# A change to a kernel

A Trainium2 kernel in Tile for eight cores. Each change is traced through the code before it is run; then its result is given, and at the end why.

## The inputs

From the reference program:

~~~python
D_MODEL = 1024
BATCH = 1
SEQ = 1024
DEPTH = 1
CHUNK = 64
Q_BLOCK = 128
N_HEADS_ATTN = 8
HEAD_DIM = 64
V_HEAD_DIM = 2 * HEAD_DIM
QK_WIDTH = N_HEADS_ATTN * 2 * HEAD_DIM
ATTN_WIDTH = N_HEADS_ATTN * V_HEAD_DIM
POOL_WINDOWS = (2, 4, 8, 16)
N_POOL_GROUPS = len(POOL_WINDOWS)
POOL_WIDTH = D_MODEL
POOL_GROUP_WIDTH = POOL_WIDTH // N_POOL_GROUPS
N_BRANCHES = 2
IN_WIDTH = 2 * QK_WIDTH + ATTN_WIDTH + POOL_WIDTH + N_BRANCHES * D_MODEL
D_FF = 4 * D_MODEL
NUM_BUCKETS = 32
MAX_DISTANCE = 128
NORM_EPS = 1e-6
SUBLN_EPS = 1e-5
NEG_INF = -1e30
kernel_name = "chunk_causal_diffattn_pool_gated_hybrid"
_drawn_inputs = setup_float32
def setup_float32(seed: int = 0) -> dict:
    key = jax.random.key(0)
    ks = jax.random.split(key, 20)
    f32 = jnp.float32
    nrm = lambda k, shape, s: jax.random.normal(k, shape, f32) * s
    return {
        "x": nrm(ks[0], (BATCH, SEQ, D_MODEL), 1.0),
        "ln_mix_g": 1.0 + nrm(ks[1], (DEPTH, D_MODEL), 0.02),
        "w_in": nrm(ks[2], (DEPTH, D_MODEL, IN_WIDTH), D_MODEL ** -0.5),
        "rel_bias_table": nrm(ks[3], (NUM_BUCKETS, N_HEADS_ATTN), 0.5),
        "lambda_q1": nrm(ks[4], (DEPTH, HEAD_DIM), 0.1),
        "lambda_k1": nrm(ks[5], (DEPTH, HEAD_DIM), 0.1),
        "lambda_q2": nrm(ks[6], (DEPTH, HEAD_DIM), 0.1),
        "lambda_k2": nrm(ks[7], (DEPTH, HEAD_DIM), 0.1),
        "subln_g": 1.0 + nrm(ks[8], (DEPTH, V_HEAD_DIM), 0.02),
        "w_proj_attn": nrm(ks[9], (DEPTH, ATTN_WIDTH, D_MODEL), ATTN_WIDTH ** -0.5),
        "w_pool_grp": nrm(ks[10], (DEPTH, N_POOL_GROUPS, POOL_GROUP_WIDTH, POOL_GROUP_WIDTH), POOL_GROUP_WIDTH ** -0.5),
        "pool_scale": 1.0 + nrm(ks[11], (DEPTH, POOL_WIDTH), 0.02),
        "w_proj_pool": nrm(ks[12], (DEPTH, POOL_WIDTH, D_MODEL), POOL_WIDTH ** -0.5),
        "w_out": nrm(ks[13], (DEPTH, D_MODEL, D_MODEL), D_MODEL ** -0.5),
        "ln_mlp_g": 1.0 + nrm(ks[14], (DEPTH, D_MODEL), 0.02),
        "w_mlp_up": nrm(ks[15], (DEPTH, D_MODEL, D_FF), D_MODEL ** -0.5),
        "w_mlp_down": nrm(ks[16], (DEPTH, D_FF, D_MODEL), D_FF ** -0.5),
        "ln_final_g": 1.0 + nrm(ks[17], (D_MODEL,), 0.02),
    }
def setup_float32(seed=0):
    import zlib
    import numpy as np
    out = dict(_drawn_inputs(seed))
    spreads = {}
    factors = {'ln_mix_g': 2.938,
     'lambda_k1': 4.504,
     'lambda_q2': 4.8,
     'subln_g': 53.491,
     'pool_scale': 17.472,
     'ln_mlp_g': 10.74,
     'ln_final_g': 8.198}
    for name, (base, spread) in spreads.items():
        noise = np.random.default_rng([zlib.crc32(name.encode()), seed]).standard_normal(out[name].shape)
        drawn = base * np.exp(spread * noise) if base else spread * noise
        out[name] = __import__('jax').numpy.asarray(drawn.astype(out[name].dtype))
    for name, factor in factors.items():
        out[name] = (out[name] * factor).astype(out[name].dtype)
    return out
def setup_inputs():
    return {k: jnp.asarray(v).astype(jnp.bfloat16) for k, v in setup_float32(0).items()}
~~~

## The kernel

This version passes the check below.

~~~python
import math
import numpy as np
import ml_dtypes
from concourse import mybir, bass
from concourse.libnrt import PhysicalAddress, get_dma_mask_from_physical, logical_to_physical_core_id
from concourse.kernels.custom_comms.operand import DstId, remote_transfer
BF = mybir.dt.bfloat16
F32 = mybir.dt.float32
ALU = mybir.AluOpType
ACTF = mybir.ActivationFunctionType
AX = mybir.AxisListType
GR = [list(range(8))]
P = 128
EPS = 1e-6
SUB_EPS = 1e-5
LAM_INIT = 0.8 - 0.6 * math.exp(-0.3 * 0)
def input_shard_spec():
    c = ("core_a", "core_b", "hbm")
    return {"rel_bias_table": (None, c)}
def _bucket(rel):
    nb, max_exact = 16, 8
    out = []
    for r in rel:
        n = abs(int(r))
        b = nb if r > 0 else 0
        if n < max_exact:
            out.append(b + n)
        else:
            v = np.log(np.float32(n) / np.float32(max_exact)) / np.float32(math.log(128 / max_exact)) * np.float32(nb - max_exact)
            out.append(b + min(max_exact + int(np.float32(v)), nb - 1))
    return out
def _onehot():
    rel = [n - 255 for n in range(384)]
    m = np.zeros((32, 384), np.float32)
    for n, b in enumerate(_bucket(rel)):
        m[b, n] += 1.0
        m[15, n] -= 1.0
    return m
def _band():
    t = np.zeros((8, 128, 4, 128), np.float32)
    tp, tt = np.meshgrid(np.arange(128), np.arange(128), indexing="ij")
    eye = np.eye(128, dtype=np.float32)
    for c in range(8):
        w = (2, 4, 8, 16)[c // 2]
        inside = (tt - tp >= 0) & (tt - tp < w)
        t[c, :, 0] = inside / w - eye
        t[c, :, 1] = (tt + 128 - tp < w) / w
        first = inside / np.minimum(tt + 1, w) - eye
        hi = first.astype(ml_dtypes.bfloat16).astype(np.float32)
        t[c, :, 2] = hi
        t[c, :, 3] = first - hi
    return t.reshape(8 * 128, 512).astype(ml_dtypes.bfloat16)
def _cores(arm):
    lg = arm.logical
    me = lg % 8
    node4 = arm.node_id_4 & 1
    phys = [logical_to_physical_core_id(lg - me + r, node4, trn_type="TRN2") for r in range(8)]
    return me, phys
def _a2a(tc, cc, sem, src, dst):
    for arm in tc.SwitchCoreId([mybir.EngineType.Pool], n=256):
        me, phys = _cores(arm)
        masks = [get_dma_mask_from_physical(phys[me], phys[r]) for r in range(8)]
        taken, tr = 0, []
        for r in sorted(range(8), key=lambda r: bin(masks[r]).count("1")):
            free = masks[r] & ~taken
            eng = [e for e in range(16) if free >> e & 1][:2]
            m = sum(1 << e for e in eng)
            taken |= m
            pa = PhysicalAddress.from_phys(phys[r])
            tr.append(remote_transfer(dst_ids=[DstId(rid=pa.rid, pnc=pa.pnc)], dma_engine_mask=m,
                                      remote_sem=cc.sems[sem].sem, src=src[:, r, :], dst=dst[:, me, :]))
        cc.remote_dma_fused(tr)
    cc.wait_inc(cc.sems[sem], 16, acquire=[dst[:]])
def _send0(tc, cc, sem, src, dst, waits=()):
    for arm in tc.SwitchCoreId([mybir.EngineType.Pool], n=256):
        me, phys = _cores(arm)
        m = get_dma_mask_from_physical(phys[me], phys[0])
        eng = [e for e in range(16) if m >> e & 1][:8]
        pa = PhysicalAddress.from_phys(phys[0])
        cc.remote_dma_fused([remote_transfer(dst_ids=[DstId(rid=pa.rid, pnc=pa.pnc)],
                                             dma_engine_mask=sum(1 << e for e in eng),
                                             remote_sem=cc.sems[sem].sem, src=src, dst=dst(me))])
        if me == 0:
            for k, t in waits:
                cc.wait_inc(cc.sems[k], 64, acquire=[t[:]])
def kernel(tc, ins, outs):
    nc = tc.nc
    out = outs[0]
    V, S, G, T, SP = nc.vector, nc.scalar, nc.gpsimd, nc.tensor, nc.sync
    ident_d = nc.inline_tensor(np.eye(128).astype(ml_dtypes.bfloat16), name="c_ident")
    flip_d = nc.inline_tensor(np.ascontiguousarray(np.eye(128)[::-1]).astype(ml_dtypes.bfloat16), name="c_flip")
    oh_d = nc.inline_tensor(_onehot().astype(ml_dtypes.bfloat16), name="c_onehot")
    band_d = nc.inline_tensor(_band(), name="c_band")
    x_d = ins["x"][0]
    win_d = ins["w_in"][0].rearrange("(k p) (s c) -> p k s c", p=P, s=6)
    with tc.sbuf_pool(name="keep", bufs=1) as kp, \
         tc.sbuf_pool(name="wts", bufs=13) as wp, \
         tc.sbuf_pool(name="work", bufs=2) as wk, \
         tc.psum_pool(name="ps", bufs=2) as pp, \
         nc.allow_non_contiguous_dma(reason="small strided loads"), \
         nc.allow_low_precision(reason="bf16 operands"), \
         tc.manual_schedule():
        early = tc.sbuf_pool(name="early", bufs=1, side="right")
        ep = early.__enter__()
        xt = [ep.tile([P, 1024], BF, name=f"x{i}") for i in range(8)]
        win = [ep.tile([P, 8, P], BF, name=f"win{s}") for s in range(4)]
        wg = ep.tile([P, 8, 256], BF, name="wg")
        ident = kp.tile([P, P], BF, name="ident")
        flip = kp.tile([P, P], BF, name="flip")
        g1 = kp.tile([P, 8], BF, name="g1")
        tab = kp.tile([32, 1], BF, name="tab")
        oh = ep.tile([32, 384], BF, name="oh")
        for i in range(4):
            SP.dma_start(out=xt[i][:], in_=x_d[i * P:(i + 1) * P, :])
        G.dma_start(out=ident[:], in_=ident_d[:, :])
        G.dma_start(out=tab[:], in_=ins["rel_bias_table"][:, :])
        G.dma_start(out=oh[:], in_=oh_d[:, :])
        G.dma_start(out=g1[:], in_=ins["ln_mix_g"][0].rearrange("(k p) -> p k", p=P))
        G.dma_start(out=flip[:], in_=flip_d[:, :])
        pid = SP.partition_id()
        for s in range(3):
            SP.dma_start(out=win[s][:], in_=win_d[:, :, s, bass.ds(pid * P, P)])
        for i in range(4, 8):
            SP.dma_start(out=xt[i][:], in_=x_d[i * P:(i + 1) * P, :])
        warm = kp.tile([P, 512], BF, name="warm")
        V.memset(warm[:], 0.0)
        one = kp.tile([P, 1], F32, name="one")
        V.memset(one[:], 1.0)
        S.activation(out=one[:], in_=one[:], func=ACTF.Exp)
        def heat(n, cols=512):
            wps = pp.tile([P, 512], F32, name="mm")
            for _ in range(n):
                T.matmul(out=wps[:, :cols], lhsT=warm[:, 0:P], rhs=warm[:, :cols], start=True, stop=True)
        heat(8)
        bsb = kp.tile([1, 384], BF, name="bsb")
        hank = kp.tile([P, 256], BF, name="hank")
        bv = bsb[0:1, :]
        hsrc = bass.AP(tensor=bv.tensor, offset=bv.offset, ap=[[bv.ap[0][0], 1], [1, P], [1, 256]])
        def ld_hank():
            bps = pp.tile([P, 384], F32, name="mm")
            T.matmul(out=bps[0:1, :], lhsT=tab[:], rhs=oh[:], start=True, stop=True)
            S.copy(out=bsb[:], in_=bps[0:1, :])
            SP.dma_start(out=hank[:], in_=hsrc)
        mhalf = kp.tile([P, 1], F32, name="mhalf")
        V.memset(mhalf[:], -0.5)
        qz = ep.tile([P, 2, 1024], BF, name="qz")
        V.memset(qz[64:128, 0, :], 0.0)
        V.memset(qz[0:64, 1, :], 0.0)
        hT = ep.tile([P, 8, 1024], BF, name="hT")
        kT = ep.tile([P, 1024], BF, name="kT")
        vt = ep.tile([P, 8, P], BF, name="vt")
        ut = ep.tile([P, 8, P], BF, name="ut")
        ssq = kp.tile([P, 8], F32, name="ssq")
        ms = kp.tile([P, 8], F32, name="ms")
        rs = kp.tile([P, 8], F32, name="rs")
        sqa = wk.tile([P, 1024], BF, name="p0")
        sqv = wk.tile([P, 1024], BF, name="p1")
        def stats(i, act):
            if act:
                S.activation(out=sqa[:], in_=xt[i][:], func=ACTF.Square, accum_out=ssq[:, i:i + 1])
            else:
                V.scalar_tensor_tensor(out=sqv[:], in0=xt[i][:], scalar=1.0, in1=xt[i][:], op0=ALU.mult, op1=ALU.mult, accum_out=ssq[:, i:i + 1])
        def rstd(i):
            V.tensor_scalar(out=ms[:, i:i + 1], in0=ssq[:, i:i + 1], scalar1=1.0 / 1024, scalar2=EPS, op0=ALU.mult, op1=ALU.add)
            G.tensor_tensor(out=rs[:, i:i + 1], in0=ms[:, i:i + 1], in1=mhalf[:], op=ALU.pow)
        def scale_x(i):
            V.tensor_scalar(out=xt[i][:], in0=xt[i][:], scalar1=rs[:, i:i + 1], scalar2=None, op0=ALU.mult)
        def trans(i, act):
            tp = pp.tile([P, 8, P], BF, name="tp")
            for k in range(8):
                T.transpose(out=tp[:, k, :], in_=xt[i][:, k * P:(k + 1) * P], identity=ident[:])
            if act:
                S.copy(out=hT[:, :, i * P:(i + 1) * P], in_=tp[:])
            else:
                V.tensor_copy(out=hT[:, :, i * P:(i + 1) * P], in_=tp[:])
        def fold(eng, w, c):
            eng.tensor_tensor(out=w[:], in0=w[:], in1=g1[:].unsqueeze(2).to_broadcast([P, 8, c]), op=ALU.mult)
        def pj(w, n):
            ps = pp.tile([P, 512], F32, name="mm")
            for k in range(8):
                T.matmul(out=ps[:], lhsT=w[:, k, :], rhs=hT[:, k, n * 512:(n + 1) * 512], start=(k == 0), stop=(k == 7))
            return ps
        def pj_q(n):
            sl = slice(n * 512, (n + 1) * 512)
            ps = pj(win[0], n)
            S.mul(out=qz[0:64, 0, sl], in_=ps[0:64, :], mul=0.125)
            S.mul(out=qz[64:128, 1, sl], in_=ps[64:128, :], mul=0.125)
        def pj_k(n):
            ps = pj(win[1], n)
            S.copy(out=kT[:, n * 512:(n + 1) * 512], in_=ps[:])
        def pj_tok(w, dst, n):
            ps = pp.tile([P, 4, P], F32, name="mm")
            for b in range(4):
                t0 = (n * 4 + b) * P
                for k in range(8):
                    T.matmul(out=ps[:, b, :], lhsT=hT[:, k, t0:t0 + P], rhs=w[:, k, :], start=(k == 0), stop=(k == 7))
            V.tensor_copy(out=dst[:, n * 4:(n + 1) * 4, :], in_=ps[:])
        stats(0, True)
        stats(1, False)
        rstd(0)
        rstd(1)
        scale_x(0)
        stats(2, True)
        scale_x(1)
        stats(3, True)
        rstd(2)
        trans(0, False)
        scale_x(2)
        ld_hank()
        lamv = ep.tile([P, 4, 64], BF, name="lamv")
        for j, n in enumerate(("lambda_q1", "lambda_k1", "lambda_q2", "lambda_k2")):
            SP.dma_start(out=lamv[:, j, :], in_=ins[n][0].partition_broadcast(P))
        gsub = kp.tile([P, 1], BF, name="gsub")
        SP.dma_start(out=gsub[:], in_=ins["subln_g"][0].rearrange("(p o) -> p o", o=1))
        SP.dma_start(out=win[3][:], in_=win_d[:, :, 3, bass.ds(pid * P, P)])
        SP.dma_start(out=wg[:], in_=ins["w_in"][0].rearrange("(k p) c -> p k c", p=P)[:, :, bass.ds(pid * 256 + 4096, 256)])
        band = ep.tile([P, 4, P], BF, name="band")
        SP.dma_start(out=band[:], in_=band_d[bass.ds(pid * P, P), :].rearrange("p (a t) -> p a t", a=4))
        psc = kp.tile([P, 8], BF, name="psc")
        SP.dma_start(out=psc[:], in_=ins["pool_scale"][0].rearrange("(k p) -> p k", p=P))
        gm = kp.tile([P, 8], BF, name="gm")
        SP.dma_start(out=gm[:], in_=ins["ln_mlp_g"][0].rearrange("(k p) -> p k", p=P))
        wgrp = kp.tile([P, 4, 2, 256], BF, name="wgrp")
        SP.dma_start(out=wgrp[:], in_=ins["w_pool_grp"][0].rearrange("g (h p) d -> p g h d", p=P))
        xo = kp.tile([P, 1024], BF, name="xo")
        SP.dma_start(out=xo[:], in_=x_d[bass.ds(pid * P, P), :])
        gf = kp.tile([P, 1024], BF, name="gf")
        SP.dma_start(out=gf[:], in_=ins["ln_final_g"][:].partition_broadcast(P))
        def ld_cols(ap, j):
            return ap.rearrange("(k p) c -> p k c", p=P)[:, :, j * 512:(j + 1) * 512], [8, 512]
        def ld_rows(ap, j):
            return ap.rearrange("(k p) c -> p k c", p=P)[:, j * 4:(j + 1) * 4, :], [4, 1024]
        views = ([ld_cols(ins["w_proj_pool"][0], j) for j in range(2)] + [ld_cols(ins["w_proj_attn"][0], j) for j in range(2)]
                 + [ld_cols(ins["w_out"][0], j) for j in range(2)] + [ld_cols(ins["w_mlp_up"][0], j) for j in range(8)]
                 + [ld_rows(ins["w_mlp_down"][0], j) for j in range(8)])
        big = []
        def load(upto):
            first = len(big)
            for view, shape in views[first:upto]:
                t = wp.tile([P] + shape, BF, name="big")
                if first and len(big) == first:
                    G.memset(t[:, 0, 0:2], 0.0)
                SP.dma_start(out=t[:], in_=view)
                big.append(t)
        load(5)
        rstd(3)
        trans(1, True)
        scale_x(3)
        trans(2, False)
        trans(3, True)
        fold(G, win[0], P)
        fold(V, win[1], P)
        fold(G, win[2], P)
        stats(4, True)
        stats(5, False)
        pj_q(0)
        stats(6, True)
        stats(7, False)
        rstd(4)
        rstd(5)
        scale_x(4)
        scale_x(5)
        rstd(6)
        rstd(7)
        scale_x(6)
        scale_x(7)
        pj_k(0)
        pj_tok(win[2], vt, 0)
        trans(4, False)
        trans(5, True)
        trans(6, False)
        trans(7, True)
        fold(G, win[3], P)
        fold(G, wg, 256)
        lt = ep.tile([P, 64], F32, name="lt")
        ls = kp.tile([P, 2], F32, name="ls")
        for j in range(2):
            V.scalar_tensor_tensor(out=lt[:], in0=lamv[:, 2 * j, :], scalar=1.0, in1=lamv[:, 2 * j + 1, :], op0=ALU.mult, op1=ALU.mult, accum_out=ls[:, j:j + 1])
        le = kp.tile([P, 2], F32, name="le")
        S.activation(out=le[:], in_=ls[:], func=ACTF.Exp)
        nlam = kp.tile([P, 1], F32, name="nlam")
        V.scalar_tensor_tensor(out=nlam[:], in0=le[:, 1:2], scalar=-LAM_INIT, in1=le[:, 0:1], op0=ALU.add, op1=ALU.subtract)
        gsubf = kp.tile([P, 1], F32, name="gsubf")
        V.tensor_scalar(out=gsubf[:], in0=gsub[:], scalar1=1.0 - LAM_INIT, scalar2=None, op0=ALU.mult)
        V.memset(hank[64:128, 192:256], -1e30)
        srcz = kp.tile([P, 8, P], BF, name="srcz")
        dstz = kp.tile([P, 8, P], BF, name="dstz")
        srcg = kp.tile([P, 8, 256], BF, name="srcg")
        dstg = kp.tile([P, 8, 256], BF, name="dstg")
        oT = kp.tile([P, 8, P], BF, name="oT")
        def half_T(w, n, evac):
            box = []
            def u0():
                box.append(pp.tile([P, 512], F32, name="mm"))
                for k in range(4):
                    T.matmul(out=box[0][:], lhsT=w[:, k, :], rhs=hT[:, k, n * 512:(n + 1) * 512], start=(k == 0), stop=False)
            def u1():
                for k in range(4, 8):
                    T.matmul(out=box[0][:], lhsT=w[:, k, :], rhs=hT[:, k, n * 512:(n + 1) * 512], start=False, stop=(k == 7))
                return lambda: evac(box[0], n)
            return [u0, u1]
        def half_tok(w, dst, n):
            box = []
            def part(b0):
                for b in (b0, b0 + 1):
                    t0 = (n * 4 + b) * P
                    for k in range(8):
                        T.matmul(out=box[0][:, b, :], lhsT=hT[:, k, t0:t0 + P], rhs=w[:, k, :], start=(k == 0), stop=(k == 7))
            def u0():
                box.append(pp.tile([P, 4, P], F32, name="mm"))
                part(0)
            def u1():
                part(2)
                return lambda: V.tensor_copy(out=dst[:, n * 4:(n + 1) * 4, :], in_=box[0][:])
            return [u0, u1]
        def ev_q(ps, n):
            sl = slice(n * 512, (n + 1) * 512)
            S.mul(out=qz[0:64, 0, sl], in_=ps[0:64, :], mul=0.125)
            S.mul(out=qz[64:128, 1, sl], in_=ps[64:128, :], mul=0.125)
        def ev_k(ps, n):
            S.copy(out=kT[:, n * 512:(n + 1) * 512], in_=ps[:])
        def ev_g(j):
            def ev(ps, n):
                S.activation(out=srcg[:, n * 4:(n + 1) * 4, j * P:(j + 1) * P], in_=ps[:].rearrange("p (b t) -> p b t", t=P), func=ACTF.Tanh, scale=0.5)
            return ev
        def pj_z(n):
            def u():
                ps = pp.tile([P, 4, P], F32, name="mm")
                for b in range(4):
                    t = n * 4 + b
                    mats = [(t, 2), (t, 3)] if t == 0 else [(t, 0), (t - 1, 1)]
                    for e, (tb, m) in enumerate(mats):
                        T.matmul(out=ps[:, b, :], lhsT=ut[:, tb, :], rhs=band[:, m, :], start=(e == 0), stop=(e == 1))
                return lambda: V.tensor_copy(out=srcz[:, n * 4:(n + 1) * 4, :], in_=ps[:])
            return [u]
        zz = kp.tile([P, 8, P], BF, name="zz")
        def grp(h):
            def u():
                ps = pp.tile([P, 4, P], F32, name="mm")
                for q in range(4):
                    g, d = 2 * h + q // 2, q % 2
                    for e in range(2):
                        T.matmul(out=ps[:, q, :], lhsT=wgrp[:, g, e, d * P:(d + 1) * P], rhs=dstz[:, 2 * g + e, :], start=(e == 0), stop=(e == 1))
                return lambda: V.tensor_tensor(out=zz[:, 4 * h:4 * h + 4, :], in0=ps[:], in1=psc[:, 4 * h:4 * h + 4].unsqueeze(2).to_broadcast([P, 4, P]), op=ALU.mult)
            return [u]
        def gated(dst, h, ps, r0):
            V.scalar_tensor_tensor(out=dst.rearrange("p (a j) t -> p a (j t)", j=2), in0=dstg[:, r0 + 2 * h:r0 + 2 + 2 * h, :], scalar=1.0,
                                   in1=ps[:].rearrange("p (a j) t -> p a (j t)", j=2), op0=ALU.add, op1=ALU.mult)
        def proj_half(w, rhs, ps):
            for b in range(4):
                for k in range(8):
                    T.matmul(out=ps[:, b, :], lhsT=w[:, k, b * P:(b + 1) * P], rhs=rhs[:, k, :], start=(k == 0), stop=(k == 7))
        oR = kp.tile([P, 8, P], BF, name="oR")
        coll = tc.collective(replica_groups=GR, shared_outs=[dstz[:], dstg[:], oR[:]], sems=3)
        cc = coll.__enter__()
        st = {}
        def qk(i, c):
            L = (i + 1) * P
            if c == 0:
                st[i] = dict(nm=wk.tile([P, 2], F32, name="nm"), l=wk.tile([P, 2], F32, name="lsum"), p=[None, None])
            s = st[i]
            sp = pp.tile([P, 1024], F32, name="S")
            b0 = max(0, (i - 1) * P)
            for n0 in range(0, L, 512):
                n1 = min(n0 + 512, L)
                lo, hi = max(n0, b0), n1
                has_b = hi > lo
                T.matmul(out=sp[:, n0:n1], lhsT=qz[:, c, i * P:(i + 1) * P], rhs=kT[:, n0:n1], start=True, stop=not has_b)
                if has_b:
                    h0 = lo - (i - 1) * P
                    T.matmul(out=sp[:, lo:hi], lhsT=flip[:], rhs=hank[:, h0:h0 + hi - lo], start=False, stop=True)
            V.tensor_reduce(out=s["nm"][:, c:c + 1], in_=sp[:, :L], op=ALU.max, axis=AX.X, negate=True)
            s["p"][c] = pt = wk.tile([P, 1024], BF, name=f"p{c}")
            def ex():
                S.activation(out=pt[:, :L], in_=sp[:, :L], func=ACTF.Exp, bias=s["nm"][:, c:c + 1], accum_out=s["l"][:, c:c + 1])
            return ex
        def combine(i):
            s, L = st[i], (i + 1) * P
            r1 = wk.tile([P, 1], F32, name="r1")
            V.reciprocal(out=r1[:], in_=s["l"][:, 1:2])
            sc = wk.tile([P, 1], F32, name="sc")
            V.scalar_tensor_tensor(out=sc[:], in0=r1[:], scalar=nlam[:], in1=s["l"][:, 0:1], op0=ALU.mult, op1=ALU.mult)
            s["a"] = at = wk.tile([P, 1024], BF, name="at")
            V.scalar_tensor_tensor(out=at[:, :L], in0=s["p"][1][:, :L], scalar=sc[:], in1=s["p"][0][:, :L], op0=ALU.mult, op1=ALU.add)
        def turn(i):
            s = st[i]
            tp = pp.tile([P, 8, P], BF, name="tp")
            for j in range(i + 1):
                T.transpose(out=tp[:, j, :], in_=s["a"][:, j * P:(j + 1) * P], identity=ident[:])
            s["aT"] = aT = wk.tile([P, 8, P], BF, name="aT")
            S.copy(out=aT[:, :i + 1, :], in_=tp[:, :i + 1, :])
        def pv(i):
            s = st[i]
            op = pp.tile([P, P], F32, name="tp")
            for j in range(i + 1):
                T.matmul(out=op[:], lhsT=s["aT"][:, j, :], rhs=vt[:, j, :], start=(j == 0), stop=(j == i))
            oss = wk.tile([P, 1], F32, name="oss")
            oj = wk.tile([P, P], BF, name="oj")
            S.activation(out=oj[:], in_=op[:], func=ACTF.Square, accum_out=oss[:])
            e2 = wk.tile([P, 1], F32, name="e2")
            V.tensor_scalar(out=e2[:], in0=s["l"][:, 0:1], scalar1=s["l"][:, 0:1], scalar2=SUB_EPS, op0=ALU.mult, op1=ALU.mult)
            om = wk.tile([P, 1], F32, name="om")
            V.scalar_tensor_tensor(out=om[:], in0=oss[:], scalar=1.0 / P, in1=e2[:], op0=ALU.mult, op1=ALU.add)
            orr = wk.tile([P, 1], F32, name="orr")
            G.tensor_tensor(out=orr[:], in0=om[:], in1=mhalf[:], op=ALU.pow)
            s["op"], s["orr"] = op, orr
        def onorm(i):
            s = st[i]
            s["on"] = on = wk.tile([P, P], BF, name="on")
            V.tensor_scalar(out=on[:], in0=s["op"][:], scalar1=s["orr"][:], scalar2=None, op0=ALU.mult)
        def oturn(i):
            s = st[i]
            tp2 = pp.tile([P, P], BF, name="tp")
            T.transpose(out=tp2[:], in_=s["on"][:], identity=ident[:])
            S.mul(out=oT[:, i, :], in_=tp2[:], mul=gsubf[:])
        units = (half_T(win[0], 1, ev_q) + half_T(win[1], 1, ev_k) + half_tok(win[2], vt, 1) + half_tok(win[3], ut, 0) + half_tok(win[3], ut, 1)
                 + pj_z(0) + pj_z(1) + half_T(wg[:, :, 0:P], 0, ev_g(0)) + half_T(wg[:, :, 0:P], 1, ev_g(0))
                 + half_T(wg[:, :, P:2 * P], 0, ev_g(1)) + half_T(wg[:, :, P:2 * P], 1, ev_g(1)))
        plan = {0: (2, 1), 1: (2, 1), 2: (2, 1), 3: (2, 1), 7: (2, 1), 6: (2, 1), 5: (2, 0), 4: (0, 0)}
        def fill(n):
            ev = []
            for _ in range(n):
                e = units.pop(0)()
                if e:
                    ev.append(e)
            return ev
        order = (0, 1, 2, 3, 7, 6, 5, 4)
        qk(0, 0)()
        qk(0, 1)()
        for pos, i in enumerate(order):
            n = order[pos + 1] if pos < 7 else None
            if n is not None:
                qk(n, 0)()
            ev = fill(plan[i][0])
            if pos > 0:
                onorm(order[pos - 1])
                oturn(order[pos - 1])
            combine(i)
            for e in ev:
                e()
            if i == 7:
                _a2a(tc, cc, 0, srcz, dstz)
                load(8)
            if i == 4:
                _a2a(tc, cc, 1, srcg, dstg)
                load(10)
            ex1 = qk(n, 1) if n is not None else None
            turn(i)
            if ex1:
                ex1()
            ev = fill(plan[i][1])
            if i == 4:
                ev = [f() for f in grp(0) + grp(1)]
            for e in ev:
                e()
            pv(i)
        early.__exit__(None, None, None)
        lpool = tc.sbuf_pool(name="late", bufs=1, side="right", reuse_waits="tile")
        lp = lpool.__enter__()
        m1 = lp.tile([P, 8, P], F32, name="m1")
        for h in range(2):
            ps = pp.tile([P, 4, P], F32, name="mm")
            proj_half(big[h], zz, ps)
            if h == 0:
                onorm(4)
                oturn(4)
                _a2a(tc, cc, 2, oT, oR)
                coll.__exit__(None, None, None)
                load(22)
            gated(m1[:, 4 * h:4 * h + 4, :], h, ps, 4)
        m2 = lp.tile([P, 8, P], F32, name="m2")
        mT = lp.tile([P, 8, P], BF, name="mT")
        for h in range(2):
            hs = slice(4 * h, 4 * h + 4)
            ps = pp.tile([P, 4, P], F32, name="mm")
            proj_half(big[2 + h], oR, ps)
            gated(m2[:, hs, :], h, ps, 0)
            V.tensor_tensor(out=mT[:, hs, :], in0=m2[:, hs, :], in1=m1[:, hs, :], op=ALU.add)
        x2 = lp.tile([P, 1024], F32, name="x2")
        x2b = lp.tile([P, 1024], BF, name="x2b")
        ss2 = kp.tile([P, 2], F32, name="ss2")
        h2T = lp.tile([P, 8, P], BF, name="h2T")
        sj = lp.tile([P, 1024], BF, name="sj")
        xp = [pp.tile([P, 512], F32, name="S") for _ in range(2)]
        for h in range(2):
            for k in range(4):
                T.matmul(out=xp[h][:], lhsT=mT[:, k, :], rhs=big[4 + h][:, k, :], start=(k == 0), stop=False)
        for h in range(2):
            for k in range(4, 8):
                T.matmul(out=xp[h][:], lhsT=mT[:, k, :], rhs=big[4 + h][:, k, :], start=False, stop=(k == 7))
        for h in range(2):
            hs = slice(h * 512, (h + 1) * 512)
            V.scalar_tensor_tensor(out=x2b[:, hs], in0=xp[h][:], scalar=0.5, in1=xo[:, hs], op0=ALU.mult, op1=ALU.add)
        for h in range(2):
            tp = pp.tile([P, 4, P], BF, name="tp")
            for k in range(4):
                T.transpose(out=tp[:, k, :], in_=x2b[:, (4 * h + k) * P:(4 * h + k + 1) * P], identity=ident[:])
            V.tensor_tensor(out=h2T[:, 4 * h:4 * h + 4, :], in0=tp[:], in1=gm[:, 4 * h:4 * h + 4].unsqueeze(2).to_broadcast([P, 4, P]), op=ALU.mult)
        for h in range(2):
            hs = slice(h * 512, (h + 1) * 512)
            V.scalar_tensor_tensor(out=x2[:, hs], in0=xp[h][:], scalar=0.5, in1=xo[:, hs], op0=ALU.mult, op1=ALU.add)
        actT = lp.tile([P, 32, P], BF, name="actT")
        def up(f, ps, k0, k1):
            for b in range(4):
                for k in range(k0, k1):
                    T.matmul(out=ps[:, b, :], lhsT=big[6 + f][:, k, b * P:(b + 1) * P], rhs=h2T[:, k, :], start=(k == 0 and b == 0), stop=(k == 7), skip_group_check=True)
        def act(f, ps):
            rl = wk.tile([P, 4, P], F32, name="p0")
            S.activation(out=rl[:], in_=ps[:], func=ACTF.Relu)
            V.tensor_tensor(out=actT[:, f * 4:f * 4 + 4, :], in0=rl[:], in1=rl[:], op=ALU.mult)
        ups = [pp.tile([P, 4, P], F32, name="mm") for _ in range(2)]
        for f in range(2):
            up(f, ups[f], 0, 4)
        for f in range(2):
            up(f, ups[f], 4, 8)
            act(f, ups[f])
        for h in range(2):
            hs = slice(h * 512, (h + 1) * 512)
            S.activation(out=sj[:, hs], in_=x2[:, hs], func=ACTF.Square, accum_out=ss2[:, h:h + 1])
        sm = kp.tile([P, 1], F32, name="sm")
        V.tensor_tensor(out=sm[:], in0=ss2[:, 0:1], in1=ss2[:, 1:2], op=ALU.add)
        sm2 = kp.tile([P, 1], F32, name="sm2")
        V.tensor_scalar(out=sm2[:], in0=sm[:], scalar1=1.0 / 1024, scalar2=EPS, op0=ALU.mult, op1=ALU.add)
        r2 = kp.tile([P, 1], F32, name="r2")
        V.reciprocal(out=r2[:], in_=sm2[:])
        for f in range(2, 8):
            ps = pp.tile([P, 4, P], F32, name="mm")
            up(f, ps, 0, 8)
            act(f, ps)
        fin = lp.tile([P, 2, 8, 512], BF, name="fin")
        G.memset(fin[:], 0.0)
        rr = lp.tile([P, 8, 1], F32, name="rr")
        G.memset(rr[:], 0.0)
        yd = [pp.tile([P, 512], F32, name="S") for _ in range(2)]
        def down(fb, h):
            T.matmul(out=yd[h][:], lhsT=actT[:, fb, :], rhs=big[14 + fb // 4][:, fb % 4, h * 512:(h + 1) * 512], start=(fb == 0), stop=(fb == 31))
        for fb in range(16):
            down(fb, 0)
            down(fb, 1)
        for h in range(2):
            for fb in range(16, 32):
                down(fb, h)
        x3 = lp.tile([P, 1024], F32, name="x3")
        x3g = lp.tile([P, 1024], BF, name="x3g")
        ss3 = kp.tile([P, 2], F32, name="ss3")
        sm3 = kp.tile([P, 1], F32, name="sm3")
        sm4 = kp.tile([P, 1], F32, name="sm4")
        r3 = kp.tile([P, 1], F32, name="r3")
        with tc.collective(replica_groups=GR, shared_outs=[fin[:], rr[:]], sems=3) as cc:
            for h in range(2):
                hs = slice(h * 512, (h + 1) * 512)
                V.scalar_tensor_tensor(out=x3[:, hs], in0=yd[h][:], scalar=r2[:], in1=x2[:, hs], op0=ALU.mult, op1=ALU.add)
                S.activation(out=sj[:, hs], in_=x3[:, hs], func=ACTF.Square, accum_out=ss3[:, h:h + 1])
                V.tensor_tensor(out=x3g[:, hs], in0=x3[:, hs], in1=gf[:, hs], op=ALU.mult)
                _send0(tc, cc, h, x3g[:, hs], lambda me, h=h: fin[:, h, me, :])
            V.tensor_tensor(out=sm3[:], in0=ss3[:, 0:1], in1=ss3[:, 1:2], op=ALU.add)
            V.tensor_scalar(out=sm4[:], in0=sm3[:], scalar1=1.0 / 1024, scalar2=EPS, op0=ALU.mult, op1=ALU.add)
            G.tensor_tensor(out=r3[:], in0=sm4[:], in1=mhalf[:], op=ALU.pow)
            _send0(tc, cc, 2, r3[:], lambda me: rr[:, me, :], [(0, fin), (1, fin), (2, rr)])
        for r in range(8):
            V.tensor_scalar(out=fin[:, :, r, :], in0=fin[:, :, r, :], scalar1=rr[:, r, :], scalar2=None, op0=ALU.mult)
            SP.dma_start(out=out[0][r * P:(r + 1) * P, :].rearrange("p (h f) -> p h f", h=2), in_=fin[:, :, r, :])
        lpool.__exit__(None, None, None)
~~~

## The check

Each version is built for the chip and then run in the instruction-level simulator with its race detector on. The run must end, and the outputs must be finite and agree with the reference within bounds. A version can fail by a data race, a semaphore race, a deadlock, NaN or inf, wrong values, a read of memory that it has not written, or a refusal by the build. The simulator fills memory that was never written with NaN and refuses most reads of bytes that still belong to an earlier tile. Tile gives a tile its slot at its first write; tiles of one tag take their slots in the order in which the code first writes them, while other ready work may be reordered; a deadlock over slots is found when the kernel is built.

## Change 1, to the kernel above

~~~diff
--- before.py
+++ after.py
@@ -96,6 +96,7 @@
     with tc.sbuf_pool(name="keep", bufs=1) as kp, \
          tc.sbuf_pool(name="wts", bufs=13) as wp, \
          tc.sbuf_pool(name="work", bufs=2) as wk, \
+         tc.sbuf_pool(name="small", bufs=4) as sp4, \
          tc.psum_pool(name="ps", bufs=2) as pp, \
          nc.allow_non_contiguous_dma(reason="small strided loads"), \
          nc.allow_low_precision(reason="bf16 operands"), \
@@ -122,7 +123,7 @@
             SP.dma_start(out=win[s][:], in_=win_d[:, :, s, bass.ds(pid * P, P)])
         for i in range(4, 8):
             SP.dma_start(out=xt[i][:], in_=x_d[i * P:(i + 1) * P, :])
-        warm = kp.tile([P, 512], BF, name="warm")
+        warm = wk.tile([P, 1024], BF, name="at")
         V.memset(warm[:], 0.0)
         one = kp.tile([P, 1], F32, name="one")
         V.memset(one[:], 1.0)
@@ -131,7 +132,7 @@
             wps = pp.tile([P, 512], F32, name="mm")
             for _ in range(n):
                 T.matmul(out=wps[:, :cols], lhsT=warm[:, 0:P], rhs=warm[:, :cols], start=True, stop=True)
-        heat(8)
+        heat(12)
         bsb = kp.tile([1, 384], BF, name="bsb")
         hank = kp.tile([P, 256], BF, name="hank")
         bv = bsb[0:1, :]
@@ -204,8 +205,11 @@
         scale_x(1)
         stats(3, True)
         rstd(2)
+        rstd(3)
         trans(0, False)
+        heat(2)
         scale_x(2)
+        scale_x(3)
         ld_hank()
         lamv = ep.tile([P, 4, 64], BF, name="lamv")
         for j, n in enumerate(("lambda_q1", "lambda_k1", "lambda_q2", "lambda_k2")):
@@ -243,35 +247,32 @@
                 SP.dma_start(out=t[:], in_=view)
                 big.append(t)
         load(5)
-        rstd(3)
         trans(1, True)
-        scale_x(3)
+        heat(2)
         trans(2, False)
+        heat(1)
         trans(3, True)
+        heat(1)
         fold(G, win[0], P)
         fold(V, win[1], P)
         fold(G, win[2], P)
         stats(4, True)
         stats(5, False)
+        stats(6, True)
         pj_q(0)
-        stats(6, True)
-        stats(7, False)
         rstd(4)
         rstd(5)
         scale_x(4)
         scale_x(5)
+        stats(7, False)
         rstd(6)
         rstd(7)
         scale_x(6)
         scale_x(7)
         pj_k(0)
-        pj_tok(win[2], vt, 0)
         trans(4, False)
         trans(5, True)
-        trans(6, False)
-        trans(7, True)
-        fold(G, win[3], P)
-        fold(G, wg, 256)
+        pj_tok(win[2], vt, 0)
         lt = ep.tile([P, 64], F32, name="lt")
         ls = kp.tile([P, 2], F32, name="ls")
         for j in range(2):
@@ -283,6 +284,10 @@
         gsubf = kp.tile([P, 1], F32, name="gsubf")
         V.tensor_scalar(out=gsubf[:], in0=gsub[:], scalar1=1.0 - LAM_INIT, scalar2=None, op0=ALU.mult)
         V.memset(hank[64:128, 192:256], -1e30)
+        trans(6, False)
+        trans(7, True)
+        fold(G, win[3], P)
+        fold(G, wg, 256)
         srcz = kp.tile([P, 8, P], BF, name="srcz")
         dstz = kp.tile([P, 8, P], BF, name="dstz")
         srcg = kp.tile([P, 8, 256], BF, name="srcg")
@@ -346,8 +351,16 @@
         def gated(dst, h, ps, r0):
             V.scalar_tensor_tensor(out=dst.rearrange("p (a j) t -> p a (j t)", j=2), in0=dstg[:, r0 + 2 * h:r0 + 2 + 2 * h, :], scalar=1.0,
                                    in1=ps[:].rearrange("p (a j) t -> p a (j t)", j=2), op0=ALU.add, op1=ALU.mult)
-        def proj_half(w, rhs, ps):
-            for b in range(4):
+        pm0 = []
+        def half_P(h):
+            def u0():
+                pm0.append(pp.tile([P, 4, P], F32, name="mm"))
+                proj_half(big[h], zz, pm0[0], 0, 2)
+            def u1():
+                proj_half(big[h], zz, pm0[0], 2, 4)
+            return [u0, u1]
+        def proj_half(w, rhs, ps, b0=0, b1=4):
+            for b in range(b0, b1):
                 for k in range(8):
                     T.matmul(out=ps[:, b, :], lhsT=w[:, k, b * P:(b + 1) * P], rhs=rhs[:, k, :], start=(k == 0), stop=(k == 7))
         oR = kp.tile([P, 8, P], BF, name="oR")
@@ -357,7 +370,7 @@
         def qk(i, c):
             L = (i + 1) * P
             if c == 0:
-                st[i] = dict(nm=wk.tile([P, 2], F32, name="nm"), l=wk.tile([P, 2], F32, name="lsum"), p=[None, None])
+                st[i] = dict(nm=sp4.tile([P, 2], F32, name="nm"), l=sp4.tile([P, 2], F32, name="lsum"), p=[None, None])
             s = st[i]
             sp = pp.tile([P, 1024], F32, name="S")
             b0 = max(0, (i - 1) * P)
@@ -376,9 +389,9 @@
             return ex
         def combine(i):
             s, L = st[i], (i + 1) * P
-            r1 = wk.tile([P, 1], F32, name="r1")
+            r1 = sp4.tile([P, 1], F32, name="r1")
             V.reciprocal(out=r1[:], in_=s["l"][:, 1:2])
-            sc = wk.tile([P, 1], F32, name="sc")
+            sc = sp4.tile([P, 1], F32, name="sc")
             V.scalar_tensor_tensor(out=sc[:], in0=r1[:], scalar=nlam[:], in1=s["l"][:, 0:1], op0=ALU.mult, op1=ALU.mult)
             s["a"] = at = wk.tile([P, 1024], BF, name="at")
             V.scalar_tensor_tensor(out=at[:, :L], in0=s["p"][1][:, :L], scalar=sc[:], in1=s["p"][0][:, :L], op0=ALU.mult, op1=ALU.add)
@@ -394,19 +407,22 @@
             op = pp.tile([P, P], F32, name="tp")
             for j in range(i + 1):
                 T.matmul(out=op[:], lhsT=s["aT"][:, j, :], rhs=vt[:, j, :], start=(j == 0), stop=(j == i))
-            oss = wk.tile([P, 1], F32, name="oss")
+            s["oss"] = oss = sp4.tile([P, 1], F32, name="oss")
             oj = wk.tile([P, P], BF, name="oj")
             S.activation(out=oj[:], in_=op[:], func=ACTF.Square, accum_out=oss[:])
-            e2 = wk.tile([P, 1], F32, name="e2")
+            s["op"] = op
+        def onrm(i):
+            s, oss = st[i], st[i]["oss"]
+            e2 = sp4.tile([P, 1], F32, name="e2")
             V.tensor_scalar(out=e2[:], in0=s["l"][:, 0:1], scalar1=s["l"][:, 0:1], scalar2=SUB_EPS, op0=ALU.mult, op1=ALU.mult)
-            om = wk.tile([P, 1], F32, name="om")
+            om = sp4.tile([P, 1], F32, name="om")
             V.scalar_tensor_tensor(out=om[:], in0=oss[:], scalar=1.0 / P, in1=e2[:], op0=ALU.mult, op1=ALU.add)
-            orr = wk.tile([P, 1], F32, name="orr")
+            orr = sp4.tile([P, 1], F32, name="orr")
             G.tensor_tensor(out=orr[:], in0=om[:], in1=mhalf[:], op=ALU.pow)
-            s["op"], s["orr"] = op, orr
+            s["orr"] = orr
         def onorm(i):
             s = st[i]
-            s["on"] = on = wk.tile([P, P], BF, name="on")
+            s["on"] = on = sp4.tile([P, P], BF, name="on")
             V.tensor_scalar(out=on[:], in0=s["op"][:], scalar1=s["orr"][:], scalar2=None, op0=ALU.mult)
         def oturn(i):
             s = st[i]
@@ -416,58 +432,68 @@
         units = (half_T(win[0], 1, ev_q) + half_T(win[1], 1, ev_k) + half_tok(win[2], vt, 1) + half_tok(win[3], ut, 0) + half_tok(win[3], ut, 1)
                  + pj_z(0) + pj_z(1) + half_T(wg[:, :, 0:P], 0, ev_g(0)) + half_T(wg[:, :, 0:P], 1, ev_g(0))
                  + half_T(wg[:, :, P:2 * P], 0, ev_g(1)) + half_T(wg[:, :, P:2 * P], 1, ev_g(1)))
-        plan = {0: (2, 1), 1: (2, 1), 2: (2, 1), 3: (2, 1), 7: (2, 1), 6: (2, 1), 5: (2, 0), 4: (0, 0)}
+        units += grp(0) + grp(1) + half_P(0)
+        plan = {0: (2, 1), 1: (2, 1), 2: (2, 1), 3: (2, 1), 7: (2, 1), 6: (2, 1), 5: (2, 2), 4: (1, 1)}
         def fill(n):
             ev = []
             for _ in range(n):
-                e = units.pop(0)()
-                if e:
-                    ev.append(e)
+                if units:
+                    e = units.pop(0)()
+                    if e:
+                        ev.append(e)
             return ev
         order = (0, 1, 2, 3, 7, 6, 5, 4)
         qk(0, 0)()
         qk(0, 1)()
         for pos, i in enumerate(order):
             n = order[pos + 1] if pos < 7 else None
+            prev = order[pos - 1] if pos > 0 else None
+            prev2 = order[pos - 2] if pos > 1 else None
             if n is not None:
                 qk(n, 0)()
             ev = fill(plan[i][0])
-            if pos > 0:
-                onorm(order[pos - 1])
-                oturn(order[pos - 1])
+            if prev2 is not None:
+                onorm(prev2)
             combine(i)
             for e in ev:
                 e()
+            ex1 = qk(n, 1) if n is not None else None
+            turn(i)
+            if prev is not None:
+                pv(prev)
+            if ex1:
+                ex1()
+            if prev2 is not None:
+                oturn(prev2)
             if i == 7:
                 _a2a(tc, cc, 0, srcz, dstz)
                 load(8)
-            if i == 4:
+            for e in fill(plan[i][1]):
+                e()
+            if prev is not None:
+                onrm(prev)
+            if i == 5:
                 _a2a(tc, cc, 1, srcg, dstg)
                 load(10)
-            ex1 = qk(n, 1) if n is not None else None
-            turn(i)
-            if ex1:
-                ex1()
-            ev = fill(plan[i][1])
-            if i == 4:
-                ev = [f() for f in grp(0) + grp(1)]
-            for e in ev:
-                e()
-            pv(i)
+        pv(4)
+        onorm(5)
+        onrm(4)
+        oturn(5)
         early.__exit__(None, None, None)
         lpool = tc.sbuf_pool(name="late", bufs=1, side="right", reuse_waits="tile")
         lp = lpool.__enter__()
         m1 = lp.tile([P, 8, P], F32, name="m1")
-        for h in range(2):
-            ps = pp.tile([P, 4, P], F32, name="mm")
-            proj_half(big[h], zz, ps)
-            if h == 0:
-                onorm(4)
-                oturn(4)
-                _a2a(tc, cc, 2, oT, oR)
-                coll.__exit__(None, None, None)
-                load(22)
-            gated(m1[:, 4 * h:4 * h + 4, :], h, ps, 4)
+        assert not units
+        pm1 = pp.tile([P, 4, P], F32, name="mm")
+        proj_half(big[1], zz, pm1, 0, 2)
+        onorm(4)
+        oturn(4)
+        _a2a(tc, cc, 2, oT, oR)
+        coll.__exit__(None, None, None)
+        load(22)
+        proj_half(big[1], zz, pm1, 2, 4)
+        gated(m1[:, 0:4, :], 0, pm0[0], 4)
+        gated(m1[:, 4:8, :], 1, pm1, 4)
         m2 = lp.tile([P, 8, P], F32, name="m2")
         mT = lp.tile([P, 8, P], BF, name="mT")
         for h in range(2):
~~~

### Trace

1. The hunks in order:
   - New pool `small` (`sp4`, 4 slots).
   - `warm` moves from `keep` to the `wk` tag `at`, as [P,1024].
   - `heat(12)`; further `heat` calls use tag `mm`.
   - `rstd(3)` and `scale_x(3)` move earlier. `stats(6)`, `stats(7)`, `pj_tok`, `trans(6)`, `trans(7)` and two folds move.
   - `half_P` and `pm0` are new; `proj_half` gains a block range.
   - `nm`, `lsum`, `r1`, `sc`, `oss`, `e2`, `om`, `orr`, `on` move to `sp4`.
   - `pv` is split into `pv` and `onrm`.
   - `units` gains `grp` and `half_P`; `plan` changes.
   - The loop delays `pv` and `onrm` by one trip, `onorm` and `oturn` by two. Both loop exchanges move.
   - The tail uses `pm0`, `pm1` and a reordered third exchange.

2. Space, per partition, with 32 B padding.
   - Added: eight tiny tags × 4 × 32 = 1024, plus `on` 4 × 256 = 1024, so 2048.
   - Removed: 8 × 2 × 32 = 512, `on` 512, `warm` 1024, so 2048. Net zero.
   - Total: early 57856, wts 106496, keep 29120, work 16896, small 2048, sum 212416.
   - The Trainium skill on SBUF gives about 208 KiB usable. It fits with about 400 B spare.
   - The late pool sums to 51232, below the 57856 that early gives back.

3. Is `warm` overwritten while `heat` still reads it? The `at` tag has two slots. `V.memset(warm[:], 0.0)` writes all 1024 columns and `heat` reads the first 512. The last `heat(1)` follows `trans(3, True)`, before any `combine`. `combine(1)` is the first that could need its slot, so nothing is lost. The `mm` tiles of `heat` have only TensorE accessors and free themselves.

4. Startup order.
   - `rstd(3)` follows `stats(3, True)`; `scale_x(3)` follows `rstd(3)` and precedes `trans(3, True)`.
   - `stats(6, True)` and `stats(7, False)` both precede `rstd(6)`, `rstd(7)` and the in-place `scale_x(6)`, `scale_x(7)`.
   - `pj_k(0)` and `pj_tok(win[2], vt, 0)` read `hT` columns 0–511, filled by `trans` 0–3.
   - `trans(6)`, `trans(7)` and the folds of `win[3]` and `wg` still precede the loop that first uses them.

5. Unit count: 10 halves for q, k, v and u, then 2 `pj_z`, 8 gate halves, 2 `grp`, 2 `half_P`: 24. The plan takes 3 in each of six trips, then 4, then 2: 24. `assert not units` holds. By trip:
   - trip 0: 0,1 | 2. Trip 1: 3,4 | 5. Trip 2: 6,7 | 8. Trip 3: 9,10 | 11.
   - trip 4 (i=7): 12,13 | 14. Trip 5 (i=6): 15,16 | 17.
   - trip 6 (i=5): 18,19 | 20,21 (`grp`). Trip 7 (i=4): 22 | 23 (`half_P`).

6. Inputs of those units. The `srcz` evacuation of unit 11 falls in trip 3, before `_a2a(tc, cc, 0, srcz, dstz)` in trip 4. The last gate evacuation (19) is emitted after `combine(5)`, before `_a2a(tc, cc, 1, srcg, dstg)` at the end of that trip. K and Q second halves evacuate by trip 1, before `qk(7, 0)` in trip 3. `vt` blocks 4–7 evacuate in trip 1, and `pv(7)` runs in trip 5.

7. Does `grp` read `dstz` before it arrives, now that it precedes exchange 1? `cc.wait_inc(cc.sems[sem], 16, acquire=[dst[:]])` for semaphore 0 was issued on Pool two trips earlier and acquires `dstz`; the matmuls are ordered behind that acquire. `dstg` is first read in the final `gated`, after its own acquire. The three exchanges keep separate semaphores.

8. `mm` slots. Trip 6: unit 19's tile is evacuated before units 20 and 21 take both slots; both are evacuated by `for e in fill(plan[i][1])`. Trip 7 puts `pm0` in one slot. The tail puts `pm1` in the other, and both `gated` calls precede the next `mm` tile. `pm0`'s columns are closed groups per block `b`; a later `start` clears bits and leaves data, as the skill's PSUM page states, so the halves keep their sums.

9. `tp` slots, two. Trips 0–1: `tp0` A, `tp1` B, `op0` A. Trip 2: `onorm(0)` frees A, then `tp2` B, `op1` A, the transpose of `on0` B. Trip 3: `onorm(1)` frees A before `turn(3)`. A middle trip repeats this: `onorm(prev2)` always precedes `turn(i)`.
   Last trip, with the letters named afresh: `tp4` in one slot (A), `op5` in the other (B), `on6` transposed into A. Then `pv(4)` is written before `onorm(5)`. Could `op4` wait for ever? A is free after the `oturn(6)` copy. Even if B were demanded, its release is `onorm(5)` on VectorE, which needs `op5` and the Pool result of `onrm(5)`, neither depending on `pv(4)`. `onrm(4)`, which does, stands behind `onorm(5)` on VectorE. No cycle.

10. SBUF slots in the loop. `aT`: `turn(i)` writes one while `aT` of `prev` is live, then `pv(prev)` frees it: two suffice. `lsum` lives from `qk(n, 0)` to `onrm` two trips later: three live at most against four. `orr` and `on` live within one trip boundary. `p0`/`p1` for trip i are freed by `combine(i)` before the third tile appears. `S` tiles are each read by max and exp before the slot returns; `ex1` merely moves after `pv(prev)`.

11. Each block passes every stage: `pv` 0,1,2,3,7,6,5 then 4; `onrm` likewise; `onorm` and `oturn` 0,1,2,3,7,6, then 5 and 4. All eight `oT` blocks are written before `_a2a(tc, cc, 2, oT, oR)`. `s["oss"]` and `s["orr"]` are set before their readers.

12. Pool order across cores. Pool meets exchange 0's wait, then `onrm(3)`'s pow. Sending `srcz` or `srcg` needs no result from a peer's later step, and every core sends before it waits. No ring of waits forms.

13. `load(22)`: `big[13]` takes the slot of `big[0]`, used up in trip 7; `big[14]` waits for the second half of `big[1]`, which TensorE runs without needing any SP load behind it. That closes.

14. Finding: no fault appears. The riskiest access is `op4`'s slot while `op5` is unread, closed by `oturn(6)` emptying the other slot and `onorm(5)` being independent of `pv(4)`. The second risk is the space total, closed by zero net growth. Arithmetic and operands are unchanged, so the version should pass.

Verdict before the run: it passes the check (chance of passing: 89 in 100).

### Result

The version passed the check.

## Why change 1 passed

A near version deadlocked:

~~~text
concourse.bass_interp.DeadlockException: Deadlock detected!
Tile lsum_643 (needed by I-650, InstActivation from kernel.py::387) is waiting for a slot of tag 'lsum' (without tag= or offset=, a tile's tag is its name) of pool 'work' (bufs=2); all of that tag's slots are held by lsum_474, lsum_549.
Tile tp_707 (needed by I-708, InstMatmult from kernel.py::429) is waiting for a slot of tag 'tp' (without tag= or offset=, a tile's tag is its name) of pool 'ps' (bufs=2); all of that tag's slots are held by tp_692, tp_699.
If the tiles on a line above must be live at the same time, raise bufs= for their tag or give some of them another tag.
[cut]
~~~

From that version to this one (the hunks that bear on the fault; 4 others are left out):

~~~diff
--- before.py
+++ after.py
@@ -97,4 +97,5 @@
          tc.sbuf_pool(name="wts", bufs=13) as wp, \
          tc.sbuf_pool(name="work", bufs=2) as wk, \
+         tc.sbuf_pool(name="small", bufs=4) as sp4, \
          tc.psum_pool(name="ps", bufs=2) as pp, \
          nc.allow_non_contiguous_dma(reason="small strided loads"), \
@@ -123,5 +124,5 @@
         for i in range(4, 8):
             SP.dma_start(out=xt[i][:], in_=x_d[i * P:(i + 1) * P, :])
-        warm = kp.tile([P, 512], BF, name="warm")
+        warm = wk.tile([P, 1024], BF, name="at")
         V.memset(warm[:], 0.0)
         one = kp.tile([P, 1], F32, name="one")
@@ -370,5 +371,5 @@
             L = (i + 1) * P
             if c == 0:
-                st[i] = dict(nm=wk.tile([P, 2], F32, name="nm"), l=wk.tile([P, 2], F32, name="lsum"), p=[None, None])
+                st[i] = dict(nm=sp4.tile([P, 2], F32, name="nm"), l=sp4.tile([P, 2], F32, name="lsum"), p=[None, None])
             s = st[i]
             sp = pp.tile([P, 1024], F32, name="S")
~~~

The place most likely to break is `lsum`. `qk(n, 0)()` first writes the tile of `n` through `accum_out=s["l"]`, and the last reader is now `onrm(prev)`, at the end of the trip. So the tiles of `prev`, `i` and `n` are live together: three. `l=sp4.tile([P, 2], F32, name="lsum")` in a pool with `bufs=4` holds them.

The near version has `l=wk.tile(...)` with two slots. Its message names exactly that: `lsum_643`, needed by the Activation I-650, waits while `lsum_474` and `lsum_549` hold both slots. A slot returns only after `onrm(prev)` has read its tile, and that read is written at the end of the trip. The message's `tp` wait is a matmul of `oturn`. Its holders are likely the `turn(i)` and `pv(prev)` tiles, both of which need ScalarE work written behind the stalled exp. The message does not name the trip, and the full cycle is cut.

The deciding rule, one slot for each tile live at once, comes from the message and the code. In the old kernel `pv(i)` read `lsum` in its own trip, so two slots sufficed.

`warm` moving to tag `at` pays for the pool: the total is 212416 of about 212992 B. With `warm` still in `keep` it would be 213440 B (not run).

On a chip. No chip run of this version is shown, and a pass in the simulator leaves that open.

The trace in hindsight. Step 10 decided it: "three live at most against four" is the count that the near version's two slots fail. Step 9's `tp` order and step 2's sum, recounted at 212416 B with about 400 B spare, also hold.

One false idea stands in two steps. Step 12 says "Pool meets exchange 0's wait", and step 7 says the wait "was issued on Pool". By default `wait_inc` executes nothing on Pool; later accesses of the buffers in `acquire=` wait for the count. Both conclusions survive: `grp` reads the acquired `dstz`, and the sends of exchanges 0 and 1 read nothing that a peer sent.

The pass settles step 9's doubt over the slot of `op4`, and that the space fits the build.

To carry over. When a software pipeline delays a tile's last reader by a trip, recount how many tiles of each tag are live at the next first write, and check whether the releasing work waits, directly or through other engines, for work that stands behind that write on the same engine.
